# A change to a kernel

A Trainium2 kernel in Tile. Each change is traced through the code before it is run; then its result is given, and at the end why.

## The reference

~~~python
import jax, jax.numpy as jnp
from jax import lax
import numpy as np
D_MODEL = 1024
BATCH = 1
SEQ = 512
DEPTH = 2
CHUNK = 64
N_MIXERS = 2
N_LAYERS_A = (DEPTH + N_MIXERS - 1) // N_MIXERS
N_LAYERS_B = DEPTH // N_MIXERS
CONV_A_WIDTH = 31
CONV_B_WIDTH = 3
N_GROUPS = 4
EXPERTS_PER_GROUP = 8
N_EXPERTS = N_GROUPS * EXPERTS_PER_GROUP
TOP_K = 2
D_EXPERT = D_MODEL // 2
ROUTE_BLOCK = 128
ALPHA = (2.0 * DEPTH) ** 0.25
BETA = (8.0 * DEPTH) ** -0.25
LN_EPS = 1e-5
kernel_name = "hybrid_conv_hmoe_deepnorm_adaln"
def layer_norm(x, g, b):
    xf = x.astype(jnp.float32)
    mu = jnp.mean(xf, axis=-1, keepdims=True)
    var = jnp.mean(jnp.square(xf - mu), axis=-1, keepdims=True)
    y = (xf - mu) * lax.rsqrt(var + LN_EPS)
    return (y * g.astype(jnp.float32) + b.astype(jnp.float32)).astype(x.dtype)
def causal_depthwise_conv(u, w):
    k = w.shape[0]
    return lax.conv_general_dilated(
        u, w[:, None, :].astype(u.dtype), window_strides=(1,), padding=[(k - 1, 0)],
        dimension_numbers=("NWC", "WIO", "NWC"), feature_group_count=u.shape[-1])
def conformer_conv(h, w_in, b_in, w_dw, b_dw, ln_g, ln_b, w_out, b_out):
    a, g = jnp.split(h @ w_in + b_in, 2, axis=-1)
    u = a * jax.nn.sigmoid(g)
    u = causal_depthwise_conv(u, w_dw) + b_dw
    u = jax.nn.silu(layer_norm(u, ln_g, ln_b))
    return u @ w_out + b_out
def short_gated_conv(h, w_in, w_dw, w_out):
    gb, gc, v = jnp.split(h @ w_in, 3, axis=-1)
    u = causal_depthwise_conv(gc * v, w_dw)
    return (gb * u) @ w_out
def hierarchical_moe(h, w_group, b_group, w_router, b_router, w_gate, w_up, w_down):
    bsz, seq, d = h.shape
    t = bsz * seq
    xf = h.reshape(t, d)
    g_logits = (xf @ w_group + b_group).astype(jnp.float32)
    g_probs = jax.nn.softmax(g_logits, axis=-1)
    g_idx = jnp.argmax(g_logits, axis=-1).astype(jnp.int32)
    g_w = jnp.take_along_axis(g_probs, g_idx[:, None], axis=-1)
    e_logits = (xf @ w_router + b_router).astype(jnp.float32).reshape(t, N_GROUPS, EXPERTS_PER_GROUP)
    e_logits = jnp.take_along_axis(e_logits, g_idx[:, None, None], axis=1)[:, 0]
    e_probs = jax.nn.softmax(e_logits, axis=-1)
    top_p, top_e = lax.top_k(e_probs, TOP_K)
    top_p = top_p / jnp.sum(top_p, axis=-1, keepdims=True)
    weights = (g_w * top_p).reshape(-1)
    flat_e = (g_idx[:, None] * EXPERTS_PER_GROUP + top_e.astype(jnp.int32)).reshape(-1)
    n_assign = t * TOP_K
    order = jnp.argsort(flat_e)
    sorted_e = flat_e[order]
    sorted_tok = (order // TOP_K).astype(jnp.int32)
    counts = jnp.zeros((N_EXPERTS,), jnp.int32).at[flat_e].add(1)
    starts = jnp.cumsum(counts) - counts
    padded = (counts + ROUTE_BLOCK - 1) // ROUTE_BLOCK * ROUTE_BLOCK
    pad_ends = jnp.cumsum(padded)
    pad_starts = pad_ends - padded
    dest = pad_starts[sorted_e] + (jnp.arange(n_assign, dtype=jnp.int32) - starts[sorted_e])
    n_slots = n_assign + N_EXPERTS * ROUTE_BLOCK
    n_blocks = n_slots // ROUTE_BLOCK
    slot_tok = jnp.full((n_slots,), t, jnp.int32).at[dest].set(sorted_tok)
    block_start = jnp.arange(n_blocks, dtype=jnp.int32) * ROUTE_BLOCK
    block_e = jnp.minimum(jnp.sum(pad_ends[None, :] <= block_start[:, None], axis=-1), N_EXPERTS - 1)
    x_pad = jnp.concatenate([xf, jnp.zeros((1, d), xf.dtype)], axis=0)
    xb = x_pad[slot_tok].reshape(n_blocks, ROUTE_BLOCK, d)
    def expert_block(args):
        xblk, e = args
        hid = jax.nn.silu(xblk @ w_gate[e]) * (xblk @ w_up[e])
        return hid @ w_down[e]
    yb = lax.map(expert_block, (xb, block_e)).reshape(n_slots, d)
    contrib = weights[order][:, None].astype(xf.dtype) * yb[dest]
    y = jnp.zeros((t, d), xf.dtype).at[sorted_tok].add(contrib)
    return y.reshape(bsz, seq, d)
def setup_inputs(seed: int = 0) -> dict:
    key = jax.random.key(seed)
    ks = jax.random.split(key, 26)
    D, F = D_MODEL, D_EXPERT
    nrm = lambda k, shape, s: jax.random.normal(k, shape, jnp.float32) * s
    return {
        "x": nrm(ks[0], (BATCH, SEQ, D), 1.0),
        "c": nrm(ks[1], (BATCH, D), 1.0),
        "ada_w": nrm(ks[2], (DEPTH, D, 6 * D), 0.5 * D ** -0.5),
        "ada_b": nrm(ks[3], (DEPTH, 6 * D), 0.01),
        "a_w_in": nrm(ks[4], (N_LAYERS_A, D, 2 * D), D ** -0.5),
        "a_b_in": nrm(ks[5], (N_LAYERS_A, 2 * D), 0.01),
        "a_w_dw": nrm(ks[6], (N_LAYERS_A, CONV_A_WIDTH, D), CONV_A_WIDTH ** -0.5),
        "a_b_dw": nrm(ks[7], (N_LAYERS_A, D), 0.01),
        "a_ln_g": 1.0 + nrm(ks[8], (N_LAYERS_A, D), 0.01),
        "a_ln_b": nrm(ks[9], (N_LAYERS_A, D), 0.01),
        "a_w_out": nrm(ks[10], (N_LAYERS_A, D, D), BETA * D ** -0.5),
        "a_b_out": nrm(ks[11], (N_LAYERS_A, D), 0.01),
        "b_w_in": nrm(ks[12], (N_LAYERS_B, D, 3 * D), D ** -0.5),
        "b_w_dw": nrm(ks[13], (N_LAYERS_B, CONV_B_WIDTH, D), CONV_B_WIDTH ** -0.5),
        "b_w_out": nrm(ks[14], (N_LAYERS_B, D, D), BETA * D ** -0.5),
        "mix_ln_g": 1.0 + nrm(ks[15], (DEPTH, D), 0.01),
        "mix_ln_b": nrm(ks[16], (DEPTH, D), 0.01),
        "ffn_ln_g": 1.0 + nrm(ks[17], (DEPTH, D), 0.01),
        "ffn_ln_b": nrm(ks[18], (DEPTH, D), 0.01),
        "r_w_group": nrm(ks[19], (DEPTH, D, N_GROUPS), D ** -0.5),
        "r_b_group": nrm(ks[20], (DEPTH, N_GROUPS), 0.01),
        "r_w_expert": nrm(ks[21], (DEPTH, D, N_EXPERTS), D ** -0.5),
        "r_b_expert": nrm(ks[22], (DEPTH, N_EXPERTS), 0.01),
        "e_w_gate": nrm(ks[23], (DEPTH, N_EXPERTS, D, F), D ** -0.5),
        "e_w_up": nrm(ks[24], (DEPTH, N_EXPERTS, D, F), D ** -0.5),
        "e_w_down": nrm(ks[25], (DEPTH, N_EXPERTS, F, D), BETA * F ** -0.5),
    }
def reference(x, c, ada_w, ada_b, a_w_in, a_b_in, a_w_dw, a_b_dw, a_ln_g, a_ln_b, a_w_out, a_b_out,
              b_w_in, b_w_dw, b_w_out, mix_ln_g, mix_ln_b, ffn_ln_g, ffn_ln_b,
              r_w_group, r_b_group, r_w_expert, r_b_expert, e_w_gate, e_w_up, e_w_down):
    c_act = jax.nn.silu(c)
    for i in range(DEPTH):
        mods = (c_act @ ada_w[i] + ada_b[i])[:, None, :]
        sh_m, sc_m, g_m, sh_f, sc_f, g_f = jnp.split(mods, 6, axis=-1)
        h = x * (1.0 + sc_m) + sh_m
        j = i // N_MIXERS
        if i % N_MIXERS == 0:
            y = conformer_conv(h, a_w_in[j], a_b_in[j], a_w_dw[j], a_b_dw[j],
                               a_ln_g[j], a_ln_b[j], a_w_out[j], a_b_out[j])
        else:
            y = short_gated_conv(h, b_w_in[j], b_w_dw[j], b_w_out[j])
        x = layer_norm(ALPHA * x + (1.0 + g_m) * y, mix_ln_g[i], mix_ln_b[i])
        h = x * (1.0 + sc_f) + sh_f
        y = hierarchical_moe(h, r_w_group[i], r_b_group[i], r_w_expert[i], r_b_expert[i],
                             e_w_gate[i], e_w_up[i], e_w_down[i])
        x = layer_norm(ALPHA * x + (1.0 + g_f) * y, ffn_ln_g[i], ffn_ln_b[i])
    return x
_drawn_inputs = setup_inputs
def setup_inputs(seed=0):
    import zlib
    import numpy as np
    out = dict(_drawn_inputs(seed))
    spreads = {}
    factors = {'a_b_in': 7.358,
     'a_b_dw': 4.652,
     'a_ln_g': 5.368,
     'a_ln_b': 7.573,
     'a_b_out': 3.825,
     'mix_ln_b': 2.744,
     'ffn_ln_g': 2.949,
     'ffn_ln_b': 8.099,
     'r_b_group': 4.645,
     'r_b_expert': 6.759}
    for name, (base, spread) in spreads.items():
        noise = np.random.default_rng([zlib.crc32(name.encode()), seed]).standard_normal(out[name].shape)
        drawn = base * np.exp(spread * noise) if base else spread * noise
        out[name] = __import__('jax').numpy.asarray(drawn.astype(out[name].dtype))
    for name, factor in factors.items():
        out[name] = (out[name] * factor).astype(out[name].dtype)
    return out
~~~

## The kernel

This version passes the check below. Parts that the changes do not touch are left out, as marked.

~~~python
from collections import deque
from contextlib import ExitStack
import concourse.bass as bass
import concourse.tile as tile
from concourse import mybir
from concourse._compat import with_exitstack
F32 = mybir.dt.float32
F32R = mybir.dt.float32r
BF = mybir.dt.bfloat16
I32 = mybir.dt.int32
AF = mybir.ActivationFunctionType
OP = mybir.AluOpType
AX = mybir.AxisListType
ET = mybir.EngineType
D = 1024
SEQ = 512
KD = 8
NQ = 4
DEPTH = 2
NE = 32
NG = 4
CAP = 64
TAPS = 31
ALPHA = (2.0 * DEPTH) ** 0.25
EPS = 1e-5
RING = 6
NW2 = 21
LAST = 3
BIG = 1e30
FAR = 4096.0
PASSES = ((2, 2), (1, 1, 1, 1), (4,), (2, 2), (3, 1), (2, 2), (4,), (2, 2), (2, 2), (3, 1), (4,), (2, 2), (2, 2),
          (2, 2), (4,), (1, 1, 1, 1))
NP = len(PASSES)
SLOTS = [n for p in PASSES for n in p]
FIRST = [sum(len(p) for p in PASSES[:g]) for g in range(NP)]
RANKS = [-2, -1] + [0] * (NE - 2)
for _r, _p in enumerate(sorted(range(2, NE), key=lambda p: (-SLOTS[p], p))):
    RANKS[_p] = _r
STEPS = (0, 2, 2, 2, 2, 1, 1, 0)
TAPS_PE = (0, 0, 0, 0, 0, 0, 0, 10)
TAPS_G = (12, 12, 12, 12, 12, 11, 11, 6)
@with_exitstack
def trunk_kernel(ctx: ExitStack, tc: tile.TileContext, x, c, ada_w, ada_b, a_w_in, a_b_in, a_w_dw, a_b_dw,
# ... lines 44 to 47 left out
    sb = ctx.enter_context(tc.tile_pool(name="sb", bufs=1))
    pp = ctx.enter_context(tc.tile_pool(name="pp", bufs=1, space=bass.MemoryType.PSUM))
    ctx.enter_context(tc.manual_schedule())
    V, S, G, PE = nc.vector, nc.scalar, nc.gpsimd, nc.tensor
    def T(shape, dt, tag, bufs=1):
        return sb.tile(shape, dt, name=tag, tag=tag, bufs=bufs)
    def W(shape, dt=F32):
        return sb.tile(shape, dt, name="w2", tag="w2", bufs=NW2)
    def M(shape, dt=F32):
        return sb.tile(shape, dt, name="w4", tag="w4", bufs=4)
    PB = {"a": 4, "b": 2, "c": 2}
    def P(tag, shape=(128, 512)):
        return pp.tile(list(shape), F32, name="p" + tag, tag=tag, bufs=PB[tag])
    def bc(ap, shape):
        return ap.to_broadcast(shape)
    todo, have = deque(), deque()
    state = {"out": 0}
    ids = {}
    def pump(n=RING):
        while todo and state["out"] < n:
            have.append(todo.popleft()())
            state["out"] += 1
    def unit():
        return have.popleft()
    def done(n=1):
        state["out"] -= n
        pump()
    def R(shape):
        return sb.tile(shape, F32, name="ring", tag="ring", bufs=RING)
    def u_ada(i, r, kp):
        def f():
            t = R([128, 2, 2048])
            nc.sync.dma_start(t, ada_w[i, kp * 256:(kp + 1) * 256, r * 2048:(r + 1) * 2048]
                              .rearrange("(k p) n -> p k n", p=128))
            return t
        return f
    def u_ada1(i, v, kq):
        def f():
            t = R([128, 4, D])
            w = ada_w[i, kq * 512:(kq + 1) * 512, v * D:(v + 1) * D].rearrange("(k p) n -> p k n", p=128)
            for z in (slice(0, 3), slice(3, 4)) if kq else (slice(0, 4),):
                nc.sync.dma_start(t[:, z], w[:, z])
            return t
        return f
    def u_ain(q):
        def f():
            t = R([128, KD, 2, 256])
            for h in (1, 0):
                nc.sync.dma_start(t[:, :, h, :], a_w_in[0, :, h * D + q * 256:h * D + q * 256 + 256]
                                  .rearrange("(k p) n -> p k n", p=128))
            return t
        return f
    def u_bin(nb):
        def f():
            t = R([128, 3, KD, 128])
            for z, part in enumerate((1, 2, 0)):
                nc.sync.dma_start(t[:, z], b_w_in[0, :, part * D + nb * 128:part * D + nb * 128 + 128]
                                  .rearrange("(k p) n -> p k n", p=128))
            return t
        return f
    def u_out(w, h):
        def f():
            t = R([128, 4, D])
            nc.sync.dma_start(t, w[h * 512:(h + 1) * 512, :].rearrange("(k p) n -> p k n", p=128))
            return t
        return f
    def experts(i, g):
        if g == 0:
            return [slice(0, 1), slice(1, 2)]
        if (i, g) not in ids:
            ids[i, g] = [bass.ds(nc.values_load(ids[i][:1, p:p + 1], engines=[ET.SP], min_val=0, max_val=NE - 1), 1)
                         for p in range(FIRST[g], FIRST[g] + len(PASSES[g]))]
        return ids[i, g]
    def u_gu(i, g, u):
        def f():
            n = 4 // len(PASSES[g])
            t = R([128, 4 // n, n, 2, 512])
            for s, e in enumerate(experts(i, g)):
                for z, w in enumerate((e_w_gate, e_w_up)):
                    nc.sync.dma_start(t[:, s, :, z, :], w[i, e, u * n * 128:(u + 1) * n * 128, :]
                                      .rearrange("o (k p) n -> p (o k) n", p=128))
            return t
        return f
    def u_dn(i, g, u):
        def f():
            n = 4 // len(PASSES[g])
            t = R([128, 4 // n, n, D])
            for s, e in enumerate(experts(i, g)):
                nc.sync.dma_start(t[:, s], e_w_down[i, e, u * n * 128:(u + 1) * n * 128, :]
                                  .rearrange("o (k p) n -> p (o k) n", p=128))
            return t
        return f
    def q_ada(i, r):
        return [u_ada(i, r, kp) for kp in range(4)]
    todo += [u_ada1(0, 1, 0), u_ada1(0, 1, 1), u_ain(0), u_ada1(0, 0, 0), u_ada1(0, 0, 1)]
    rest = deque(q_ada(0, 1) + q_ada(0, 2) + q_ada(1, 0))
    for nb, n in enumerate(STEPS):
        todo += [u_ain(nb // 2)] if nb and nb % 2 == 0 else []
        todo += [rest.popleft() for _ in range(n)]
    for i in range(DEPTH):
        if i == 1:
            todo += [u_bin(nb) for nb in range(3)] + [u_ada1(1, 4, 0), u_ada1(1, 4, 1)] + [u_bin(nb) for nb in range(3, KD)]
        else:
            todo += list(rest)[:-1]
        todo += [u_out((a_w_out, b_w_out)[i][0], h) for h in range(2)]
        todo += [u_ada1(1, 5, 0), u_ada1(1, 5, 1)] if i else list(rest)[-1:] + q_ada(1, 1)
        for g in range(NP):
            n = len(PASSES[g])
            todo += [u_gu(i, g, u) for u in range(2 * n)] + [u_dn(i, g, u) for u in range(n)]
    rows = [W([128, 128]) for _ in range(5)]
    RC = {}
    def prow(E, t, r, ap):
        n = ap.shape[0]
        E.dma_start(rows[t][r:r + n, :], ap)
        return r + n
    r = prow(nc.sync, 0, 0, c.rearrange("o (r p) -> (o r) p", p=128))
    prow(nc.sync, 0, r, ada_b.rearrange("l (r p) -> (l r) p", p=128))
    X = T([128, NQ, D], F32, "X")
    nc.sync.dma_start(X, x[0].rearrange("(q p) d -> p q d", p=128))
    pump(1)
    r = 0
    for name, ap in (("b_in", a_b_in), ("b_dw", a_b_dw), ("ln_g", a_ln_g), ("ln_b", a_ln_b), ("b_out", a_b_out),
                     ("mg", mix_ln_g), ("mb", mix_ln_b), ("fg", ffn_ln_g), ("fb", ffn_ln_b)):
        RC[name] = r
        r = prow(nc.sync, 1, r, ap.rearrange("l (r p) -> (l r) p", p=128))
        if name == "b_out":
            pump(2)
# ... lines 175 to 179 left out
    def half(q, h):
        return X[:, q, h * 512:(h + 1) * 512]
    def load_router(i):
        t = W([128, KD, NG + NE])
        S.dma_start(t[:, :, :NG], r_w_group[i].rearrange("(k p) n -> p k n", p=128))
        S.dma_start(t[:, :, NG:], r_w_expert[i].rearrange("(k p) n -> p k n", p=128))
        return t
    def fold_router(i, rw, aff, off):
        p = P("c")
        for k in range(KD):
            PE.matmul(p[:, :NG + NE], bc(off[:, k:k + 1], [128, 128]), rw[:, k, :], start=k == 0, stop=k == KD - 1)
        V.tensor_add(rb[:, i, :], rb[:, i, :], p[:, :NG + NE])
        V.tensor_mul(rw, rw, bc(aff[:, :, None], [128, KD, NG + NE]))
    IOTA = dict(allow_small_or_imprecise_dtypes=True)
    jp = W([128, 128], I32)
    G.iota(jp, pattern=[[1, 128]], base=0, channel_multiplier=-1)
    ident = T([128, 128], F32, "ident")
    V.tensor_scalar(ident, jp, 0.0, None, op0=OP.is_equal)
    before = T([128, 128], BF, "before")
    V.tensor_scalar(before, jp, 0.0, None, op0=OP.is_gt)
# ... lines 200 to 206 left out
    U = T([128, KD * SEQ], F32, "RC")
# ... lines 208 to 217 left out
    G.iota(ecol[:, 0:1], pattern=[[0, 1]], base=0, channel_multiplier=1, **IOTA)
    V.tensor_scalar(ecol[:, 1:2], ecol[:, 0:1], -1.0, float(NE), op0=OP.mult, op1=OP.add)
    V.tensor_scalar(ecol[:, 2:3], ecol[:, 0:1], 2.0, None, op0=OP.is_ge)
    V.tensor_scalar(ecol[:, 3:4], ecol[:, 0:1], 2.0, 0.0, op0=OP.subtract, op1=OP.min)
# ... lines 222 to 227 left out
    for kind in set(PASSES):
        if len(kind) > 1:
            t = side[kind] = T([128, len(kind)], F32, "side%d" % (len(side),))
            V.memset(t, 0.0)
            o = 0
            for s, n in enumerate(kind):
                for _ in range(n):
                    V.memset(t[o:o + 32, s:s + 1], 1.0)
                    o += 32
    rb = T([128, DEPTH, NG + NE], F32, "rb")
    for i in range(DEPTH):
        G.dma_start(rb[:, i, :NG], bc(r_b_group[i:i + 1, :], [128, NG]))
        G.dma_start(rb[:, i, NG:], bc(r_b_expert[i:i + 1, :], [128, NE]))
    colA = T([128, 104], F32, "colA")
    colP = T([128, n1], F32, "colP")
    dwc = W([128, TAPS * 8])
    dwb = T([128, 24], F32, "dwb")
    def columns(t, n, dst):
        p = P("b")
        PE.transpose(p[:, :n], rows[t][:n, :], ident[:n, :n])
        V.tensor_copy(dst, p[:, :n])
    def pcol(name, j, n=1):
        return colP[:, RC[name] + j:RC[name] + j + n]
# ... lines 251 to 253 left out
    cw = W([128, KD, 32])
    V.tensor_copy(cw, bc(cact[:, :, None], [128, KD, 32]))
    mods = [T([128, 48], F32, f"mods{i}") for i in range(DEPTH)]
    class Ada:
        def __init__(self, i, v, tag, n=2):
            self.i, self.v, self.n, self.tag, self.k, self.p = i, v, n, tag, 0, None
        def step(self, n=1):
            for _ in range(n):
                if self.p is None:
                    self.p = P(self.tag, (128, 256 * self.n))
                w = unit()
                c = 256 * self.n
                for kk in range(4 // self.n):
                    for j in range(4):
                        PE.matmul(self.p[32 * j:32 * j + 32, :], cw[:, self.k, :], w[:, kk, j * c:(j + 1) * c],
                                  start=self.k == 0, stop=self.k == KD - 1)
                    self.k += 1
                done()
            return self
        def copy(self):
            self.s = W([128, 256 * self.n])
            S.activation(self.s, self.p, AF.Copy)
            return self
        def finish(self):
# ... lines 278 to 281 left out
            o = self.v * 8
            z = slice(o, o + 4 * n)
            V.tensor_add(mods[i][:, z].rearrange("p (j b) -> p b j", b=n),
                         q.rearrange("p (b j r) -> p b j r", b=n, r=32)[:, :, :, 0],
                         colA[:, 8 + i * 48:][:, z].rearrange("p (j b) -> p b j", b=n))
            for v in (1, 2, 4, 5):
                if self.v <= v < self.v + self.n:
                    V.tensor_scalar(mod(i, v), mod(i, v), 1.0, None, op0=OP.add)
    def mod(i, v):
        return mods[i][:, v * 8:v * 8 + 8]
    def affine(g, b, sc, sh):
        a = T([128, KD], F32, "affA", 2)
        o = T([128, KD], F32, "affB", 2)
        V.tensor_mul(a, g, sc)
        V.tensor_mul(o, b, sc)
        V.tensor_add(o, o, sh)
        return a, o
    def row(cols, scale=1.0, tag="b"):
        res = []
        for h in range(2):
            p = P(tag)
            for b in range(4):
                PE.transpose(p[:, b * 128:(b + 1) * 128], bc(cols[:, h * 4 + b:h * 4 + b + 1], [128, 128]), ident)
            res.append(W([128, 512]))
            S.activation(res[h], p, AF.Copy, scale=scale)
        return res
    def split(hi, lo, x, E=None):
        S.activation(hi, x, AF.Copy)
        (E or V).tensor_sub(lo, x, hi.bitcast(F32))
    def mm3(p, ah, al, bh, bl, start, stop):
        PE.matmul(p, ah, bh, start=start, stop=False)
        PE.matmul(p, ah, bl, start=False, stop=False)
        PE.matmul(p, al, bh, start=False, stop=stop)
    def spread(halves, then=None):
        st = T([128, 2, 6], F32, "bst", 2)
        for h in range(2):
            V.bn_stats(st[:, h, :], halves[h])
        mv = T([128, 4], F32, "mv", 2)
        V.bn_aggr(mv[:, 0:2], st)
        if then:
            then()
        S.activation(mv[:, 2:3], mv[:, 1:2], AF.Sqrt, bias=epst, scale=1.0)
        return mv
    def invert(mv):
        V.reciprocal(mv[:, 2:3], mv[:, 2:3])
        V.tensor_scalar(mv[:, 3:4], mv[:, 0:1], mv[:, 2:3], -1.0, op0=OP.mult, op1=OP.mult)
    def ln(q, then=None):
        mv = spread([half(q, 0), half(q, 1)], then)
        invert(mv)
        for h in range(2):
            S.activation(half(q, h), half(q, h), AF.Identity, bias=mv[:, 3:4], scale=mv[:, 2:3])
    def to_channels(q, a, o):
        res = []
        for h in range(2):
# ... lines 336 to 340 left out
            for b in range(4):
                k = h * 4 + b
                if h == 0:
                    S.activation(t[:, b, :], p[:, b, :], AF.Identity, bias=o[:, k:k + 1], scale=a[:, k:k + 1])
                else:
                    V.tensor_scalar(t[:, b, :], p[:, b, :], a[:, k:k + 1], o[:, k:k + 1], op0=OP.mult, op1=OP.add)
            res.append(t)
        return res
    def scale_rows(q, a, o):
        for h in range(2):
            G.tensor_mul(half(q, h), half(q, h), a[h])
            G.tensor_add(half(q, h), half(q, h), o[h])
    class Out:
        def __init__(self, grow):
            self.w, self.grow, self.ws, self.u, self.ready = [unit(), unit()], grow, {}, {}, -1
        def fold(self, k):
            self.ws[k] = []
            for h in range(2):
                z = self.w[k // 4][:, k % 4, h * 512:(h + 1) * 512]
                G.tensor_mul(z, z, self.grow[h])
                hi = W([128, 512], F32R)
                S.activation(hi, z, AF.Copy)
                self.ws[k].append((hi, W([128, 512], F32R), z))
        def low(self, k):
            self.ready = k
            for hi, lo, z in self.ws[k]:
                V.tensor_sub(lo, z, hi.bitcast(F32))
            if k % 4 == 3:
                done()
        def early(self, k, u):
            t = W([128, 512], F32R), W([128, 512], F32R)
            split(*t, u)
            self.u[k] = t
        def run(self, uT, pre, uh, ul, extra, turn, copies, logits, choose, fill):
            def u(k):
                if k not in self.u:
                    pre(k)
                    S.activation(uh[:, k, :], uT[k // 2][:, k % 2, :], AF.Copy)
            def u_low(k):
                if k not in self.u:
                    V.tensor_sub(ul[:, k, :], uT[k // 2][:, k % 2, :], uh[:, k, :].bitcast(F32))
                    self.u[k] = uh[:, k, :], ul[:, k, :]
            def prod(k, q, halves=(0, 1)):
                qs = slice(q * 128, (q + 1) * 128)
                ukh, ukl = self.u[k]
                for h in halves:
                    mm3(acc[q, h], ukh[:, qs], ukl[:, qs], *self.ws[k][h][:2], start=k == 0, stop=k == KD - 1)
# ... lines 388 to 396 left out
            for k in range(KD):
                if k + 2 < KD:
                    self.fold(k + 2)
                    u(k + 2)
                if k + 1 < KD:
                    u_low(k + 1)
                    if k + 1 > self.ready:
                        self.low(k + 1)
                if extra and k == KD - 3:
                    for q in range(NQ):
                        extra(q)
                if k < KD - LAST:
                    for q in range(NQ):
                        prod(k, q)
            for q in range(NQ):
                if q < 3:
                    for k in last:
                        prod(k, q)
                    if q == 2:
                        turn(0)
                else:
                    for h in range(2):
                        for k in last:
                            prod(k, q, (h,))
                        if h == 0:
                            turn(1)
                for h in range(2):
                    V.scalar_tensor_tensor(half(q, h), half(q, h), ALPHA, acc[q, h], op0=OP.mult, op1=OP.add)
                ln(q, (lambda: copies(q - 2)) if q >= 2 else None)
            turn(2)
            copies(2)
            logits(0)
            logits(1)
            fill.step()
            turn(3)
            copies(3)
            choose(0, 2)
            logits(2)
            logits(3)
            choose(2, 4)
            fill.step(2 * fill.n - 1).copy()
    xT = [M([128, 2, SEQ]) for _ in range(4)]
    for k in range(KD):
        p = P("a")
        for q in range(NQ):
            PE.transpose(p[:, q * 128:(q + 1) * 128], X[:, q, k * 128:(k + 1) * 128], ident)
        if k % 2:
            S.activation(xT[k // 2][:, k % 2, :], p, AF.Copy)
        else:
            V.tensor_copy(xT[k // 2][:, k % 2, :], p)
    Ada(0, 1, "b", 1).step(2).copy().finish()
    hT = T([128, KD, SEQ], F32, "RB")
    for k in range(KD):
        if k % 3 == 2:
            S.activation(hT[:, k, :], xT[k // 2][:, k % 2, :], AF.Copy, scale=mod(0, 1)[:, k:k + 1])
        else:
            V.tensor_scalar(hT[:, k, :], xT[k // 2][:, k % 2, :], mod(0, 1)[:, k:k + 1], None, op0=OP.mult)
    def columns_of_taps():
        for t, n, dst in ((1, n1, colP), (2, 128, dwc[:, :128]), (3, 120, dwc[:, 128:]), (4, 24, dwb)):
            columns(t, n, dst)
    class Shift:
        def spread(self):
            self.c = W([128, KD, 32])
            V.tensor_copy(self.c, bc(mod(0, 0)[:, :, None], [128, KD, 32]))
        def step(self, w):
            p = P("b", (128, 128))
            for k in range(KD):
                for j in range(4):
                    PE.matmul(p[32 * j:32 * j + 32, :], self.c[:, k, :], w[:, k, j // 2, j % 2 * 128:j % 2 * 128 + 128],
                              start=k == 0, stop=k == KD - 1)
            self.s = W([128, 128])
            S.activation(self.s, p, AF.Copy)
        def finish(self):
            q = P("b", (128, 128))
            PE.transpose(q, self.s, ident)
            V.tensor_add(shb.rearrange("p (h e) -> p h e", h=2), q.rearrange("p (h e r) -> p h e r", h=2, r=32)[:, :, :, 0],
                         pcol("b_in", 0, 16).rearrange("p (h e) -> p h e", h=2)[:, :, :2])
    uT = [M([128, 2, SEQ]) for _ in range(4)]
    vt = [uT[k // 2][:, k % 2, :] for k in range(KD)]
    def conv(nb):
        u = ut[nb]
        def src(j):
            return u[:, j:j + SEQ], dwc[:, j * 8 + nb:j * 8 + nb + 1]
        ne, ng = TAPS_PE[nb], TAPS_G[nb]
        vp = W([128, 512])
        for j in range(ng):
            a, wj = src(j)
            z = W([128, 512]) if j else vp
            S.activation(z, a, AF.Copy, scale=wj)
            if j:
# ... lines 487 to 492 left out
        for n, j in enumerate(range(ng + ne, TAPS)):
            a, wj = src(j)
            if n == 1 and nb >= 2:
                V.scalar_tensor_tensor(acc[n], a, wj, m0, op0=OP.mult, op1=OP.subtract)
            elif n < 2:
                V.tensor_scalar(acc[n], a, wj, 0.0 if n else pcol("b_dw", nb), op0=OP.mult, op1=OP.add)
            else:
                V.scalar_tensor_tensor(acc[n % 2], a, wj, acc[n % 2], op0=OP.mult, op1=OP.add)
        if nb == KD - 1:
            V.tensor_add(vp, vp, acc[1])
            V.tensor_add(vp, vp, pe)
            V.tensor_add(vt[nb], vp, acc[0])
        else:
            t = W([128, 512])
            V.tensor_copy(t, acc[1])
# ... lines 508 to 512 left out
    def build_diag(nb):
        diag[nb] = [W([128, 4, 128]) for _ in range(0, TAPS_PE[nb], 4)]
        for j in range(TAPS_PE[nb]):
            t = TAPS_G[nb] + j
            S.activation(diag[nb][j // 4][:, j % 4, :], ident, AF.Copy, scale=dwc[:, t * 8 + nb:t * 8 + nb + 1])
    def moments(k):
        sq = W([128, 512])
        S.activation(sq, vt[k], AF.Square)
        for z, src in enumerate((vt[k], sq)):
            for q in range(NQ):
                PE.matmul(pm[32 * q:32 * q + 32, z, :], mw[:, 32 * q:32 * q + 32], src[:, q * 128:(q + 1) * 128],
                          start=k == 0 and z == 0, stop=k == KD - 1 and z == 1)
    def gate(nb):
        pg, pa = pga[nb]
        b = shb if nb < 2 else pcol("b_in", 0, 16)
        sg = W([128, 512])
        S.activation(sg, pg, AF.Sigmoid, bias=b[:, 2 + nb:3 + nb] if nb < 2 else b[:, 8 + nb:9 + nb], scale=1.0)
        V.scalar_tensor_tensor(ut[nb][:, TAPS - 1:], pa, b[:, nb:nb + 1], sg, op0=OP.add, op1=OP.mult)
    first, share, pga = Ada(0, 0, "b", 1), Shift(), {}
    rounds = [Ada(0, 2, "c"), Ada(0, 4, "c"), Ada(1, 0, "c")]
    full = None
    w = None
    for nb in range(KD):
        if nb % 2 == 0:
            w = unit()
        s = slice((nb % 2) * 128, (nb % 2) * 128 + 128)
        pg, pa = pga[nb] = P("a"), P("a")
        for p, h in ((pg, 1), (pa, 0)):
# ... lines 541 to 588 left out
        if nb == 3:
            grow = row(mod(0, 2), tag="a")
            gbc = T([128, KD], F32, "cact")
            V.scalar_tensor_tensor(gbc, pcol("b_out", 0, 8), 1.0 / ALPHA, mod(0, 2), op0=OP.mult, op1=OP.mult)
        if nb == 4:
            gb = row(gbc, tag="a")
# ... lines 595 to 599 left out
    moments(KD - 2)
    rnd = rounds[0]
    moments(KD - 1)
    S.activation(warm, epst, AF.Sqrt)
    mm = W([128, 4, 128])
    S.activation(mm[:, 0], pm[:, 0], AF.Square)
    V.tensor_copy(mm[:, 1], pm[:, 0])
    V.tensor_sub(mm[:, 0], pm[:, 1], mm[:, 0])
    S.activation(mm[:, 2], mm[:, 0], AF.Sqrt, bias=epst, scale=1.0)
    S.activation(warm, epst, AF.Silu)
    V.reciprocal(mm[:, 2], mm[:, 2])
    V.scalar_tensor_tensor(mm[:, 3], mm[:, 1], -1.0, mm[:, 2], op0=OP.mult, op1=OP.mult)
    rnd.step()
    aff, off = affine(pcol("mg", 0, 8), pcol("mb", 0, 8), mod(0, 4), mod(0, 3))
    res = Out(grow)
    res.fold(0)
    rsb = [W([128, 512]) for _ in range(2)]
    for z in range(2):
        pr = P("a")
        for q in range(NQ):
            PE.matmul(pr[:, q * 128:(q + 1) * 128], pick[:, q, :], mm[:, 2 + z], start=True, stop=True)
        if z:
            V.tensor_copy(rsb[z], pr)
        else:
            S.activation(rsb[z], pr, AF.Copy)
    fold_router(0, rw, aff, off)
    rnd.step()
    def add_bias(q):
        for h in range(2):
            G.tensor_add(half(q, h), half(q, h), gb[h])
    def conv_norm(k):
        V.tensor_mul(vt[k], vt[k], rsb[0])
        V.tensor_add(vt[k], vt[k], rsb[1])
        S.activation(vt[k], vt[k], AF.Silu, bias=pcol("ln_b", k), scale=pcol("ln_g", k))
    pre = conv_norm
    for i in range(DEPTH):
        L = W([128, NQ, NG + NE])
        O = T([128, NQ, NE], BF, "r_O")
        r4 = T([128, 7, NQ], F32, "r_4")
        gm, m1, m2, gw, w1, rest, kk = [r4[:, n, :] for n in range(7)]
        nh, nl = T([128, KD, SEQ], F32R, "RB"), T([128, KD, SEQ], F32R, "RC")
        flex = Ada(1, 5, "c", 1) if i else Ada(1, 2, "c")
        def b4(ap, n):
            return bc(ap[:, :, None], [128, NQ, n])
        hr = {}
        def turn(q):
            hr[q] = [P("b", (128, 4, 128)) for _ in range(2)]
            for k in range(KD):
                PE.transpose(hr[q][k // 4][:, k % 4, :], X[:, q, k * 128:(k + 1) * 128], ident)
        def copies(q):
            for h in range(2):
                t = W([128, 4, 128])
                if h and q == NQ - 1:
                    V.tensor_copy(t, hr[q][h])
                else:
                    S.activation(t, hr[q][h], AF.Copy)
                hr[q][h] = t
        def logits(q):
            p = P("a")
            for k in range(KD):
                PE.matmul(p[:, :3 * (NG + NE)].rearrange("p (r n) -> p r n", r=3), hr[q][k // 4][:, k % 4, :],
                          bc(rw[:, k, None, :], [128, 3, NG + NE]), start=k == 0, stop=k == KD - 1)
            V.tensor_add(L[:, q, :], p[:, :NG + NE], rb[:, i, :])
        o1, o2 = W([128, NQ, NE]), W([128, NQ, NE])
        Lg, Le = L[:, :, :NG], L[:, :, NG:]
        go = T([128, NQ, NG], F32, "r_go")
        def first_max(dst, m, src, kk):
            sh = list(src.shape)
            V.tensor_reduce(m, src, axis=AX.X, op=OP.max)
            V.tensor_tensor(dst, src, bc(m[:, :, None], sh), op=OP.is_equal)
            V.tensor_mul(dst, dst, bc(rev[:, None, NE - sh[2]:], sh))
            V.tensor_reduce(kk, dst, axis=AX.X, op=OP.max)
            V.tensor_tensor(dst, dst, bc(kk[:, :, None], sh), op=OP.is_equal)
        def choose(q0, q1):
            z = slice(q0, q1)
            first_max(go[:, z], gm[:, z], Lg[:, z], kk[:, z])
            V.tensor_scalar(go[:, z], go[:, z], -1.0, BIG, op0=OP.add, op1=OP.mult)
            Leg = Le[:, z].rearrange("p q (g e) -> p q g e", g=NG)
            V.tensor_add(Leg, Leg, bc(go[:, z, :, None], [128, q1 - q0, NG, NE // NG]))
            first_max(o1[:, z], m1[:, z], Le[:, z], kk[:, z])
            V.scalar_tensor_tensor(Le[:, z], o1[:, z], -BIG, Le[:, z], op0=OP.mult, op1=OP.add)
            first_max(o2[:, z], m2[:, z], Le[:, z], kk[:, z])
            V.tensor_add(O[:, z], o1[:, z], o2[:, z])
        res.run(uT, pre, nh, nl, None if i else add_bias, turn, copies, logits, choose, flex)
        for q in range(NQ):
            qs = slice(q * 128, (q + 1) * 128)
            split(nh[:, :, qs], nl[:, :, qs], X[:, q, :].rearrange("p (k n) -> p k n", n=128), G)
        cnt = P("b")
        for q in range(NQ):
            PE.matmul(cnt[:, :NE], ones_b, O[:, q, :], start=q == 0, stop=q == NQ - 1)
        cntc = P("b")
        for q in range(NQ):
            PE.matmul(cntc[:NE, :1], O[:, q, :], ones_b[:, :1], start=q == 0, stop=q == NQ - 1)
        pos = P("a", (128, NQ, 128))
        for q in range(NQ):
            for j in range(q):
                PE.matmul(pos[:, q, :NE], ones_b, O[:, j, :], start=j == 0, stop=False)
            PE.matmul(pos[:, q, :NE], before, O[:, q, :], start=q == 0, stop=True)
        VW = W([128, 2, NQ, NE])
        V.scalar_tensor_tensor(VW[:, 0], pos[:, :, :NE], FAR, O, op0=OP.add, op1=OP.mult)
        V.tensor_scalar(VW[:, 0], VW[:, 0], -FAR, None, op0=OP.add)
        def hits(dst, e):
            V.tensor_tensor(dst, bc(slot[:, None, :dst.shape[2]], dst.shape), bc(e[:, :, None], dst.shape),
                            op=OP.is_equal)
        def onehot(t, g, at):
            o = s = 0
            while s < len(PASSES[g]):
                n = PASSES[g].count(PASSES[g][s])
                c = 32 * PASSES[g][s]
                e = FIRST[g] + s
                sh = [128, t.shape[1], n, c]
                V.tensor_tensor(t[:, :, o:o + n * c].rearrange("p q (n c) -> p q n c", c=c),
                                bc(slot[:, None, None, :c], sh), bc(at[:, :, e:e + n, None], sh), op=OP.is_equal)
                s += n
                o += n * c
        def single(g, at, dt):
            t = W([128, NQ, 128], dt)
            onehot(t, g, at)
            return t, None
        def pair(Q, at):
            if Q == NP // 2:
                return single(NP - 1, at, F32R)
            t = [W([128, 2, 256], F32R) for _ in range(2)]
            for h in range(2):
                for j in range(2):
                    onehot(t[h][:, :, j * 128:j * 128 + 128], 2 * Q - 1 + j, at[:, 2 * h:2 * h + 2])
            return t
        def oh(Q, q, j=None):
            if ohs[Q][1] is None:
                return ohs[Q][0][:, q, :]
            r = ohs[Q][q // 2][:, q % 2, :]
            return r if j is None else r[:, j * 128:j * 128 + 128]
        def xe(Q, k, j=None):
            r = xes[Q][k // 4][:, k % 4, :]
            return r if j is None or Q % (NP // 2) == 0 else r[:, j * 128:j * 128 + 128]
        def gather(Q, k0):
            p = P("c", (128, 2, 256))
            n = 128 if Q % (NP // 2) == 0 else 256
            for k in (k0, k0 + 1):
                z = slice(k * 128, k * 128 + 128)
                for q in range(NQ):
                    if Q == 0:
# ... lines 742 to 744 left out
                    if n == 128:
                        o = bc(o[:, None, :], [128, 2, 128])
                    for part, src in enumerate((nh, nl)):
                        PE.matmul(p[:, k - k0], src[:, k, q * 128:(q + 1) * 128], o, start=q == 0 and part == 0,
                                  stop=q == NQ - 1 and part == 1)
            k = k0
            S.activation(xe(Q, k), p[:, 0, :n], AF.Identity, bias=off[:, k:k + 1], scale=aff[:, k:k + 1])
            k = k0 + 1
            V.tensor_scalar(xe(Q, k), p[:, 1, :n], aff[:, k:k + 1], off[:, k:k + 1], op0=OP.mult, op1=OP.add)
        ohs = [single(0, VW[:, 0], F32)]
        xes = [[W([128, 4, 128]) for _ in range(2)]]
        rk = W([NE, 3, NE])
        kc = T([NE, 2], F32, "r_kc")
        V.memset(rk[:, 1, :], 1.0)
        V.scalar_tensor_tensor(rk[:, 0, :], cnt[:NE, :NE], 2.0 * NE, rev[:NE, :], op0=OP.mult, op1=OP.add)
        V.scalar_tensor_tensor(kc[:, 1:2], cntc[:NE, :1], 2.0 * NE, ecol[:, 1:2], op0=OP.mult, op1=OP.add)
        S.activation(kc[:, 0:1], cntc[:NE, :1], AF.Copy)
        V.scalar_tensor_tensor(rk[:, 2, 2:], rk[:, 0, 2:], kc[:, 1:2], rk[:, 1, 2:], op0=OP.is_gt, op1=OP.mult,
                               accum_out=kc[:, 1:2])
        V.tensor_scalar(kc[:, 1:2], kc[:, 1:2], ecol[:, 2:3], ecol[:, 3:4], op0=OP.mult, op1=OP.add)
        perm = rk[:, 0, :]
        V.tensor_scalar(perm, rank, kc[:, 1:2], None, op0=OP.is_equal)
        def by_expert(z):
            p = P("a")
            for q in range(NQ):
                PE.transpose(p[:NE, q * 128:(q + 1) * 128], VW[:, z, q, :], ident)
            t = W([NE, 512])
            S.activation(t, p[:NE, :], AF.Copy)
            return t
        def by_place(t, tag):
            p = P("a", (128, NQ, 128))
            for q in range(NQ):
                PE.matmul(p[:, q, :NE], t[:, q * 128:(q + 1) * 128], perm, start=True, stop=True)
            d = T([128, NQ, NE], F32, tag)
            V.tensor_copy(d, p[:, :, :NE])
            return d
        t = by_expert(0)
        gather(0, 0)
        gather(0, 2)
        Vd = by_place(t, "Vd")
        pid = P("a")
        PE.matmul(pid[:1, :NE], ecol[:, 0:1], perm, start=True, stop=True)
        PE.matmul(pid[:1, NE:2 * NE], kc[:, 0:1], perm, start=True, stop=True)
        ids[i] = T([1, NE], I32, "ids")
        V.tensor_copy(ids[i], pid[:1, :NE])
        nbf = W([1, 2, NE, 8])
        V.tensor_tensor(nbf[:, 0], bc(lim[:, None, :], [1, NE, 8]), bc(cap[:, :, None], [1, NE, 8]), op=OP.add)
        V.tensor_tensor(nbf[:, 1], bc(pid[:1, NE:2 * NE, None], [1, NE, 8]), nbf[:, 0], op=OP.is_gt)
        nbi = T([1, NE + 1], I32, "nbi")
        ge = T([128, NQ, NG], F32, "r_ge")
        V.tensor_sub(ge, Lg, b4(gm, NG))
        S.activation(ge, ge, AF.Exp)
        V.tensor_sub(m2, m2, m1)
        S.activation(m2, m2, AF.Exp)
        V.tensor_reduce(gw, ge, axis=AX.X, op=OP.add)
        V.reciprocal(gw, gw)
        V.tensor_scalar(w1, m2, 1.0, None, op0=OP.add)
        V.reciprocal(w1, w1)
        V.tensor_mul(w1, w1, gw)
        V.tensor_mul(m2, m2, w1)
        V.tensor_mul(o1, o1, b4(w1, NE))
        V.tensor_mul(o2, o2, b4(m2, NE))
        V.tensor_add(VW[:, 1], o1, o2)
        def counts():
            nbs = W([1, NE + 1])
            V.tensor_reduce(nbs[:, :NE], nbf[:, 1], axis=AX.X, op=OP.add)
            V.tensor_reduce(nbs[:, NE:], nbs[:, :NE], axis=AX.X, op=OP.max)
            V.tensor_copy(nbi, nbs)
        def cmat(ohq, C=None):
            p = P("c")
            for q in range(NQ):
                PE.transpose(p[:, q * 128:(q + 1) * 128], ohq(q), ident)
            if C is None:
                C = W([128, 512], F32R)
            S.activation(C, p, AF.Copy)
            return C
        def slot_weights(ohq, e, kind):
            n = len(kind)
            p = P("c")
            for q in range(NQ):
                PE.matmul(p[:, :n], ohq(q), Wd[:, q, e:e + n], start=q == 0, stop=q == NQ - 1)
            w = T([128, 5], F32, "ws", 4)
            if n == 1:
                V.tensor_copy(w[:, 4:5], p[:, :1])
            else:
                V.scalar_tensor_tensor(w[:, :n], p[:, :n], 1.0, side[kind], op0=OP.mult, op1=OP.mult,
                                       accum_out=w[:, 4:5])
            return w[:, 4:5]
        def add_out(q, d, p):
            V.tensor_add(half(q, d), half(q, d), p)
        def combine(pend, j):
            if pend is not None:
                C, ys = pend
                q, d = divmod(j, 2)
                p = P("b")
                for z in range(2):
                    PE.matmul(p, C[:, q * 128:(q + 1) * 128], ys[d][z], start=z == 0, stop=z == 1)
                add_out(q, d, p)
        def block(e, rest, eid, tiles):
            (C, yh, yl, oh), (xa, xb), ox, wt = tiles
            t = oh.rearrange("p (q c) -> p q c", q=NQ)
            for s in range(2):
                hits(t[:, :, s * CAP:(s + 1) * CAP], rest)
            w = slot_weights(lambda q: t[:, q, :].bitcast(F32), e, (4,))
            cmat(lambda q: t[:, q, :].bitcast(F32), C)
            for h, xt in enumerate((xa, xb)):
                p = P("c")
# ... lines 852 to 883 left out
            for d in range(2):
                z = slice(d * 64, d * 64 + 64)
                V.scalar_tensor_tensor(xa[z], p[z], w[z], GF[d][z], op0=OP.mult, op1=OP.mult)
            split(yh, yl, xa)
            for q in range(NQ):
                for d in range(2):
                    p = P("b")
                    z = slice(d * 64, d * 64 + 64)
                    for j in range(2):
                        PE.matmul(p, C[z, q * 128:(q + 1) * 128], (yh, yl)[j][z], start=j == 0, stop=j == 1)
                    add_out(q, d, p)
        def blocks(j):
            return nc.values_load(nbi[:1, j:j + 1], min_val=0, max_val=SEQ // CAP)
        def beyond():
            most = blocks(NE)
            with tc.If(most > 0):
                tiles = ([W([128, 512], F32R) for _ in range(4)], [W([128, 512]) for _ in range(2)],
                         [W([128, 4, 128]) for _ in range(2)], M([128, 2, 512]))
                for e in range(NE):
                    n = blocks(e)
                    with tc.If(n > 0):
                        eid = bass.ds(nc.values_load(ids[i][:1, e:e + 1], engines=[ET.Activation], min_val=0,
                                                     max_val=NE - 1), 1)
                        V.tensor_scalar(rest, Vd[:, :, e], float(CAP - 32 * SLOTS[e]), None, op0=OP.add)
                        with tc.For_i(0, n):
                            V.tensor_scalar(rest, rest, -float(CAP), None, op0=OP.add)
                            block(e, rest, eid, tiles)
        sums = {}
        def residual(q, tag):
            sums[q] = [P(tag), P(tag)]
            for d in range(2):
                PE.matmul(sums[q][d], ident, half(q, d), start=True, stop=False)
        pend = None
        for g, kind in enumerate(PASSES):
            Q, j = (g + 1) // 2, (g + 1) % 2
            ns = len(kind)
            per = 4 // ns
            cols, o = [], 0
            for n in kind:
                cols.append((32 * o, 32 * (o + n)))
                o += n
            ohq = lambda q: oh(Q, q, j).bitcast(F32)
            final = g == NP - 1 and i == DEPTH - 1
            if g == NP - 1:
                beyond()
            pgu = [P("a"), P("a")]
            for k in range(KD):
# ... lines 931 to 947 left out
                if g == 0:
# ... lines 949 to 958 left out
                    elif k == 6:
                        GF = row(mod(i, 5))
                if i == DEPTH - 1 and g == NP - 1 and k == 6:
                    arow, brow = row(pcol("fg", i * 8, 8)), row(pcol("fb", i * 8, 8))
                if k == 5:
                    ws = slot_weights(ohq, FIRST[g], kind)
                    C = cmat(ohq)
# ... lines 966 to 971 left out
            def ahead(n):
                if Q < NP // 2:
                    first = g == max(0, 2 * Q - 1)
                    if first and n == 0:
                        xes.append([M([128, 4, 256]) if Q + 1 < NP // 2 else W([128, 4, 128]) for _ in range(2)])
                    for k0 in (4 * n, 4 * n + 2) if Q == 0 else (4 * j + 2 * n,):
                        gather(Q + 1, k0)
            ahead(0)
# ... lines 980 to 986 left out
            for f in range(4):
# ... lines 988 to 990 left out
                if g == NP - 1 and f == 3:
                    order.sort(key=lambda t: t[1])
                for d, s in order:
                    a, b = cols[s]
# ... lines 995 to 1001 left out
            for d in range(2):
                y = W([128, 512])
                V.scalar_tensor_tensor(y, pd[d], ws, GF[d], op0=OP.mult, op1=OP.mult)
                yh, yl = W([128, 512], F32R), W([128, 512], F32R)
                split(yh, yl, y)
# ... lines 1007 to 1015 left out
        if i == DEPTH - 1:
            C, ys = pend
            mvs = {}
            for n in range(NQ + 1):
# ... lines 1020 to 1030 left out
                for h in range(2):
                    t = half(q, h)
                    if h == 0 or q == NQ - 1:
                        V.scalar_tensor_tensor(t, sums[q][h], mv[:, 0:1], arow[h], op0=OP.subtract, op1=OP.mult)
                        V.scalar_tensor_tensor(t, t, mv[:, 2:3], brow[h], op0=OP.mult, op1=OP.add)
                    else:
# ... lines 1037 to 1046 left out
        def channels(q):
            qs = slice(q * 128, (q + 1) * 128)
            for h, t in enumerate(to_channels(q, aff, off)):
                split(hh[:, 4 * h:4 * h + 4, qs], hl[:, 4 * h:4 * h + 4, qs], t, G)
        def weights(w, parts, E=None):
            res = []
            for z, h in parts:
                s = W([128, 4, 128], F32R), W([128, 4, 128], F32R)
                split(*s, w[:, z, 4 * h:4 * h + 4, :], E)
                res.append(s)
            return res
        def products(z, qs):
            for k in range(KD):
                wh, wl = ws[2 * z + k // 4]
                mm3(pw[z][:, qs], wh[:, k % 4, :], wl[:, k % 4, :], hh[:, k, qs], hl[:, k, qs], start=k == 0,
                    stop=k == KD - 1)
# ... lines 1063 to 1120 left out
_INS = ['x', 'c', 'ada_w', 'ada_b', 'a_w_in', 'a_b_in', 'a_w_dw', 'a_b_dw', 'a_ln_g', 'a_ln_b', 'a_w_out', 'a_b_out',
        'b_w_in', 'b_w_dw', 'b_w_out', 'mix_ln_g', 'mix_ln_b', 'ffn_ln_g', 'ffn_ln_b', 'r_w_group', 'r_b_group',
        'r_w_expert', 'r_b_expert', 'e_w_gate', 'e_w_up', 'e_w_down']
_OUTS = [((1, 512, 1024), 'float32')]
def kernel(**inputs):
# ... lines 1126 to 1132 left out
    for name in _INS:
        a = _np.ascontiguousarray(inputs[name])
        arrays[f"in_{name}_dram"] = a
        args.append(nc.dram_tensor(f"in_{name}_dram", a.shape, _mybir.dt.from_np(a.dtype), kind="ExternalInput").ap())
    for i, (shape, dtype) in enumerate(_OUTS):
        dt = _mybir.dt.from_np(_np.dtype(dtype))
        args.append(nc.dram_tensor(f"out_{i}_dram", shape, dt, kind="ExternalOutput").ap())
# ... lines 1140 to 1145 left out
~~~

## The check

Each version is built for the chip and then run in the instruction-level simulator with its race detector on. The run must end, and the outputs must be finite and agree with the reference within bounds. A version can fail by a data race, a semaphore race, a deadlock, NaN or inf, wrong values, a read of memory that it has not written, or a refusal by the build. The simulator fills memory that was never written with NaN and refuses most reads of bytes that still belong to an earlier tile. Tile gives a tile its slot at its first write; tiles of one tag take their slots in the order in which the code first writes them, while other ready work may be reordered; a deadlock over slots is found when the kernel is built. The race detector takes semaphore waits and drains, with what follows from them, as order. Queue order serves between TensorE's matmuls and transposes, except in the row-tile case below; on another engine it does not order a compute instruction's write after an earlier compute instruction's read, whatever the distance. It also counts as data races, when nothing orders them, two engines on one PSUM bank and 32-partition quadrant, reads included; two matmuls from different row tiles of one tiling mode into one bank and quadrant; and two Pool instructions in which different Q7 cores both read or both write the same 16 partitions, the cores being counted from each operand's start partition. A wait on an engine's compute instruction covers its earlier compute instructions. Most reads of SBUF or PSUM bytes last written under another tensor's name are refused, padding included.

## Change 1, to the kernel above

~~~diff
--- before.py
+++ after.py
@@ -1,5 +1,6 @@
 from collections import deque
 from contextlib import ExitStack
+from itertools import zip_longest
 import concourse.bass as bass
 import concourse.tile as tile
 from concourse import mybir
@@ -430,10 +431,9 @@
             fill.step()
             turn(3)
             copies(3)
-            choose(0, 2)
             logits(2)
             logits(3)
-            choose(2, 4)
+            choose()
             fill.step(2 * fill.n - 1).copy()
     xT = [M([128, 2, SEQ]) for _ in range(4)]
     for k in range(KD):
@@ -633,14 +633,20 @@
         S.activation(vt[k], vt[k], AF.Silu, bias=pcol("ln_b", k), scale=pcol("ln_g", k))
     pre = conv_norm
     for i in range(DEPTH):
-        L = W([128, NQ, NG + NE])
+        small = W([128, 512])
+        def part(o, *shape):
+            n = 1
+            for d in shape:
+                n *= d
+            t = small[:, o:o + n]
+            return t if len(shape) == 1 else t.rearrange("p (a b) -> p a b", a=shape[0])
+        go, ge = part(144, NQ, NG), part(160, NQ, NG)
+        m1, m2, w1, kk = [part(176 + 16 * n, NQ, NG) for n in range(4)]
+        gm, gw, kg = [part(240 + 4 * n, NQ) for n in range(3)]
         O = T([128, NQ, NE], BF, "r_O")
-        r4 = T([128, 7, NQ], F32, "r_4")
-        gm, m1, m2, gw, w1, rest, kk = [r4[:, n, :] for n in range(7)]
+        rest = T([128, NQ], F32, "rest")
         nh, nl = T([128, KD, SEQ], F32R, "RB"), T([128, KD, SEQ], F32R, "RC")
         flex = Ada(1, 5, "c", 1) if i else Ada(1, 2, "c")
-        def b4(ap, n):
-            return bc(ap[:, :, None], [128, NQ, n])
         hr = {}
         def turn(q):
             hr[q] = [P("b", (128, 4, 128)) for _ in range(2)]
@@ -659,27 +665,33 @@
             for k in range(KD):
                 PE.matmul(p[:, :3 * (NG + NE)].rearrange("p (r n) -> p r n", r=3), hr[q][k // 4][:, k % 4, :],
                           bc(rw[:, k, None, :], [128, 3, NG + NE]), start=k == 0, stop=k == KD - 1)
-            V.tensor_add(L[:, q, :], p[:, :NG + NE], rb[:, i, :])
+            V.tensor_add(Lg[:, q, :], p[:, :NG], rb[:, i, :NG])
+            V.tensor_add(Ew[:, q, :], p[:, NG:NG + NE], rb[:, i, NG:])
         o1, o2 = W([128, NQ, NE]), W([128, NQ, NE])
-        Lg, Le = L[:, :, :NG], L[:, :, NG:]
-        go = T([128, NQ, NG], F32, "r_go")
+        Lg, Ew = part(0, NQ, NG), part(16, NQ, NE)
+        El, e1, e2 = [t.rearrange("p q (g e) -> p (q g) e", g=NG) for t in (Ew, o1, o2)]
+        Fl = lambda t: t.rearrange("p a b -> p (a b)")
         def first_max(dst, m, src, kk):
             sh = list(src.shape)
             V.tensor_reduce(m, src, axis=AX.X, op=OP.max)
+            yield
             V.tensor_tensor(dst, src, bc(m[:, :, None], sh), op=OP.is_equal)
+            yield
             V.tensor_mul(dst, dst, bc(rev[:, None, NE - sh[2]:], sh))
+            yield
             V.tensor_reduce(kk, dst, axis=AX.X, op=OP.max)
+            yield
             V.tensor_tensor(dst, dst, bc(kk[:, :, None], sh), op=OP.is_equal)
-        def choose(q0, q1):
-            z = slice(q0, q1)
-            first_max(go[:, z], gm[:, z], Lg[:, z], kk[:, z])
-            V.tensor_scalar(go[:, z], go[:, z], -1.0, BIG, op0=OP.add, op1=OP.mult)
-            Leg = Le[:, z].rearrange("p q (g e) -> p q g e", g=NG)
-            V.tensor_add(Leg, Leg, bc(go[:, z, :, None], [128, q1 - q0, NG, NE // NG]))
-            first_max(o1[:, z], m1[:, z], Le[:, z], kk[:, z])
-            V.scalar_tensor_tensor(Le[:, z], o1[:, z], -BIG, Le[:, z], op0=OP.mult, op1=OP.add)
-            first_max(o2[:, z], m2[:, z], Le[:, z], kk[:, z])
-            V.tensor_add(O[:, z], o1[:, z], o2[:, z])
+        def choose():
+            for _ in zip_longest(first_max(e1, Fl(m1), El, Fl(kk)), first_max(go, gm, Lg, kg)):
+                pass
+            V.scalar_tensor_tensor(Ew, o1, -BIG, Ew, op0=OP.mult, op1=OP.add)
+            for _ in first_max(e2, Fl(m2), El, Fl(kk)):
+                pass
+            V.tensor_add(O, o1, o2)
+            V.tensor_mul(by_group(O), by_group(O), bc(go[:, :, :, None], [128, NQ, NG, NE // NG]))
+        def by_group(t):
+            return t.rearrange("p q (g e) -> p q g e", g=NG)
         res.run(uT, pre, nh, nl, None if i else add_bias, turn, copies, logits, choose, flex)
         for q in range(NQ):
             qs = slice(q * 128, (q + 1) * 128)
@@ -791,8 +803,7 @@
         V.tensor_tensor(nbf[:, 0], bc(lim[:, None, :], [1, NE, 8]), bc(cap[:, :, None], [1, NE, 8]), op=OP.add)
         V.tensor_tensor(nbf[:, 1], bc(pid[:1, NE:2 * NE, None], [1, NE, 8]), nbf[:, 0], op=OP.is_gt)
         nbi = T([1, NE + 1], I32, "nbi")
-        ge = T([128, NQ, NG], F32, "r_ge")
-        V.tensor_sub(ge, Lg, b4(gm, NG))
+        V.tensor_sub(ge, Lg, bc(gm[:, :, None], [128, NQ, NG]))
         S.activation(ge, ge, AF.Exp)
         V.tensor_sub(m2, m2, m1)
         S.activation(m2, m2, AF.Exp)
@@ -800,10 +811,11 @@
         V.reciprocal(gw, gw)
         V.tensor_scalar(w1, m2, 1.0, None, op0=OP.add)
         V.reciprocal(w1, w1)
-        V.tensor_mul(w1, w1, gw)
+        V.tensor_mul(go, go, bc(gw[:, :, None], [128, NQ, NG]))
+        V.tensor_mul(w1, w1, go)
         V.tensor_mul(m2, m2, w1)
-        V.tensor_mul(o1, o1, b4(w1, NE))
-        V.tensor_mul(o2, o2, b4(m2, NE))
+        V.tensor_mul(by_group(o1), by_group(o1), bc(w1[:, :, :, None], [128, NQ, NG, NE // NG]))
+        V.tensor_mul(by_group(o2), by_group(o2), bc(m2[:, :, :, None], [128, NQ, NG, NE // NG]))
         V.tensor_add(VW[:, 1], o1, o2)
         def counts():
             nbs = W([1, NE + 1])
~~~

### Trace

1. Hunks in order.
 - `from itertools import zip_longest` is added.
 - `Out.run`: the two `choose(q0, q1)` calls become one `choose()` after `logits(3)`.
 - Layer setup: the `L`, `r_4` and `b4` definitions go. `small = W([128, 512])` (tag w2) is cut by `part` into views, and `rest` becomes its own tile of tag "rest".
 - `logits`: one add out of PSUM becomes two, into `Lg` and `Ew`.
 - `first_max` becomes a generator. `choose` finds the top two inside every group and masks `O` by the group one-hot `go`. `by_group` is new.
 - `ge` loses its own tile; its subtraction uses `bc`.
 - The weights `w1` and `m2` become [128, 4, 4], and `o1` and `o2` are scaled by group.

2. Do the views of `small` overlap? `Lg` has columns 0–15, `Ew` 16–143 (4·32 = 128), `go` 144–159 and `ge` 160–175. `m1`, `m2`, `w1` and `kk` start at 176, 192, 208 and 224, 16 columns each, ending at 239. `gm`, `gw` and `kg` start at 240, 244 and 248, 4 columns each, ending at 251. All are disjoint and below 512. The slot is 2048 bytes, the size of other w2 tiles such as `W([128, 512])`, so w2 does not grow. The removed tags took 128 + 64 + 64 bytes and "rest" takes 32.

3. Does the generator form drop an instruction? `first_max` has four yields and a fifth instruction after the last one. In `for _ in zip_longest(a, b)`, trips 1 to 4 emit reduce, compare, multiply and reduce for both. On the fifth trip `a` emits its final compare and stops; `zip_longest` still has `b` active and calls it, so `b` emits its final compare too, and then both are exhausted. The plain `for _ in first_max(e2, ...)` likewise reaches its final compare before stopping. All 15 instructions appear. The interleaved pair uses `kk` for one and `kg` for the other, so neither overwrites the other's index.

4. Shapes of the expert search. `El` is `Ew` as "p (q g) e": q steps 32 and g steps 8, so (q g) is one step of 8 with count 16, giving [128, 16, 8]. `Fl(m1)` is [128, 16], matching the reduction over X. `rev[:, None, NE - sh[2]:]` is `rev[:, None, 24:]`, broadcast to [128, 16, 8]. The group search has sh[2] = 4 and takes `rev[:, None, 28:]`, as before. The writer of `rev` is in lines left out, but `rk[:, 0, :]` pairs it with `ecol[:, 1:2]`, which is 32 − e. On that reading its last eight entries are 8..1: positive and descending, so the first tied entry wins, as in `top_k` and `argmax`.

5. Is the selection still the reference's? Row (q, g) of `e1` becomes the one-hot of its group's maximum. `V.scalar_tensor_tensor(Ew, o1, -BIG, Ew, ...)` lowers only those entries, one in each group of eight, and seven finite ones remain for `e2`. `V.tensor_add(O, o1, o2)` gives eight ones per token. The multiplication by `go[:, :, :, None]` over [128, 4, 4, 8] keeps the two in the chosen group. Values 0 and 1 are exact in BF16. `go` is still a plain one-hot there, because the old −1 and BIG transformation is gone and the scaling by `gw` comes later.

6. Weights. `gm` is unchanged, so `ge` is exp(logit − max), its sum over g is `gw`, and the reciprocal is the probability of the chosen group. `m2 - m1` is at most 0 in every group and finite, since the −BIG entry is never the second maximum; its exponential is within [0, 1]. `w1` becomes 1/(1 + e), times `go` already scaled by `gw`, hence zero in the other groups. `m2` is multiplied by that `w1`. `by_group(o1)` times `w1[:, :, :, None]` keeps one weight per token. Multiplication order alone differs; no zero meets an inf.

7. Operand rules. Each broadcast multiply has partition plus three free dimensions (q, g, e), which is the three 3-D patterns that the Trainium skill's page on DVE scalar operands gives for `s3s3d3_tt`. All operands of these multiplies are SBUF tiles starting at partition 0. In `logits` each add has one PSUM input, `p[:, :NG]` or `p[:, NG:NG + NE]`, and `rb` in SBUF, within the PSUM page's limit of one PSUM tensor input for VectorE. Mixed BF16 and F32 inputs stand in `VW[:, 0]` too, where F32 `pos` meets BF16 `O`; VectorE converts both to FP32 by its page. The BF16 output goes to SBUF, not PSUM.

8. Who writes each view before it is read? `Lg` and `Ew` get all four q from `logits(0)` to `logits(3)`, each emitted before `choose()`. The earlier `choose(0, 2)` needed only q 0 and 1; the new whole-tile reads come after q 3. `gm`, `kg`, `m1`, `kk` and `m2` come from reductions, `ge` from the subtraction, `gw` from a reduction and `w1` from `tensor_scalar(w1, m2, ...)`. Columns 252–511 are never written, nor read by a printed line.

9. Order between engines. `S.activation(ge, ge, AF.Exp)` and `S.activation(m2, m2, AF.Exp)` share `small` with VectorE. They are ordinary Tile accesses, so read-after-write and write-after-read waits are generated; sharing one tile can only add waits. `O` is now written twice by VectorE, and `PE.matmul(cnt[:, :NE], ones_b, O[:, q, :], ...)` comes after `res.run` returns, so it depends on the masking multiply.

10. Slot order of w2: could the longer life of `small` close a cycle? Its first write is in `logits(0)`, where `L` had its own. Then come `copies(3)`, `o1`, `o2` and the `copy()` of `fill`, in the same order as before. `small` is last read by the multiplication of `o2`; `L` ended at the `ge` subtraction. Between those two lines no printed W tile is first written, and `o1` and `o2` are already held beyond them. The next first write therefore does not stand ahead of the release. The two "a" PSUM tiles of `logits(2)` and `logits(3)` are released by adds no longer behind `choose(0, 2)`.

11. `rest`. Its first write is `V.tensor_scalar(rest, Vd[:, :, e], ...)` inside `If(n > 0)`, ahead of the `For_i` that updates it and passes it to `hits`. Every expert's branch rewrites it before reading, so a skipped branch leaves nothing unwritten. With one buffer, layer 1's tile follows layer 0's last use; `tiles` are likewise made outside the conditionals and shared by every expert's `block` call. `beyond` is printed here; `block` is partly left out.

12. Names. `part` is rebound inside `gather` as a loop variable local to that function, and in `u_bin` local to `f`. Printed uses of `L`, `Le`, `r4` and `b4` are all replaced. `by_group` is defined before `res.run` calls `choose`. Uses in left-out lines cannot be judged.

13. Forecast: no fault follows from the printed lines. The riskiest new access is the in-place multiply of `O` by `go`; it is closed by the generator finishing `go` in step 3 and by PE reading `O` only after `res.run`. Next comes `rest` first written inside a conditional, closed by the write in each branch. A pass is expected.

Verdict before the run: it passes the check (chance of passing: 88 in 100).

### Result

The version passed the check.

## Why change 1 passed

A near version gave wrong values:

~~~text
output 0 (1, 512, 1024): relative error 1.811e-01 (under 2e-2 is asked for); farthest at (0, 464, 87): -4.150285720825195 for -0.39961275458335876
~~~

From that version to this one:

~~~diff
--- before.py
+++ after.py
@@ -1,4 +1,5 @@
 from collections import deque
 from contextlib import ExitStack
+from itertools import zip_longest
 import concourse.bass as bass
 import concourse.tile as tile
@@ -683,5 +684,5 @@
             V.tensor_tensor(dst, dst, bc(kk[:, :, None], sh), op=OP.is_equal)
         def choose():
-            for _ in zip(first_max(e1, Fl(m1), El, Fl(kk)), first_max(go, gm, Lg, kg)):
+            for _ in zip_longest(first_max(e1, Fl(m1), El, Fl(kk)), first_max(go, gm, Lg, kg)):
                 pass
             V.scalar_tensor_tensor(Ew, o1, -BIG, Ew, op0=OP.mult, op1=OP.add)
~~~

The rule comes from the code and Python's iteration. `first_max` has five instructions and four `yield` lines, so its last compare, `V.tensor_tensor(dst, dst, bc(kk[:, :, None], sh), op=OP.is_equal)`, runs only if the generator is resumed a fifth time. In the near version `zip` resumes the expert search first. That search emits its compare and ends, and `zip` stops without resuming the group search. `go` is therefore left as the tie-break product from `V.tensor_mul(dst, dst, bc(rev[:, None, NE - sh[2]:], sh))`, with the value of `rev` at the chosen group in place of 1.

Those finite values then enter twice: `O` is multiplied by `go`, which feeds counts and slot positions, and `w1` is multiplied by the scaled `go`, which feeds both expert weights. The message fits: finite output, relative error 1.811e-01, and -4.150285720825195 for -0.39961275458335876. No run separates the share of routing from that of weights.

In the passing version `zip_longest` goes on until both generators are exhausted, so `go` becomes a one-hot before the mask and the weights use it. The rest holds: the top two are taken inside each group of eight, and the mask keeps only the chosen group's pair. How the passing version behaves on a chip was not run.

The trace in hindsight. The forecast was right. Step 3 decided it: on the fifth trip the first generator ends and `zip_longest` still resumes the second, giving 15 instructions (three searches of five). Step 5 then uses `go` as a one-hot. Step 11 is false in one place: it says `tiles` are made outside the conditionals, but the code makes them inside `with tc.If(most > 0):`, outside only each expert's `tc.If(n > 0)`; its point about `rest` does not need this. Step 7 says too much with "each": `V.tensor_mul(go, go, bc(gw[:, :, None], [128, NQ, NG]))` has two free dimensions, which changes nothing. The pass agrees with step 4's reading of `rev`, whose writer is left out. It settles step 12's doubt about uses in left-out lines: the version built and ran. Step 11 leaned on `block`, which is partly left out; nothing printed shows whether its branches ran on this input.

To carry over. When straight-line code is turned into generators that are interleaved, check that each one is resumed past its last `yield`; `zip` stops at the first exhausted generator and drops the final instruction of a later one of equal length.
